# A change to a kernel

A Trainium2 kernel in raw Bass. Each change is traced through the code before it is run; then its result is given, and at the end why.

## The inputs

From the reference program:

~~~python
D_MODEL = 1024
BATCH = 1
SEQ = 512
DEPTH = 2
HEAD_DIM = 64
N_HEADS_A = 8
N_HEADS_B = 8
WIDTH_A = N_HEADS_A * HEAD_DIM
WIDTH_B = N_HEADS_B * HEAD_DIM
DILATED_CONFIGS = ((128, 1), (512, 4), (2048, 16))
SEG = 128
Q_BLOCK = 128
RET_HEADS = 4
RET_QK_DIM = D_MODEL // RET_HEADS
RET_V_DIM = 2 * D_MODEL // RET_HEADS
RET_CHUNK = 128
MLP_HIDDEN = 4 * D_MODEL
RMS_EPS = 1e-6
GN_EPS = 1e-6
EVEN_IN = 3 * WIDTH_A + 3 * WIDTH_B + N_HEADS_B
ODD_IN = 6 * D_MODEL
N_EVEN = (DEPTH + 1) // 2
N_ODD = DEPTH // 2
kernel_name = "hybrid_dilated_fox_retention_trunk"
_drawn_inputs = setup_inputs
def setup_inputs(seed: int = 0) -> dict:
    key = jax.random.key(seed)
    ks = jax.random.split(key, 12)
    f32 = jnp.float32
    out_scale = (2.0 * DEPTH) ** -0.5
    def dense(k, shape, fan_in, scale=1.0):
        return jax.random.normal(k, shape, f32) * (scale * fan_in ** -0.5)
    return {
        "x": jax.random.normal(ks[0], (BATCH, SEQ, D_MODEL), f32),
        "norm_mix_g": 1.0 + 0.02 * jax.random.normal(ks[1], (DEPTH, D_MODEL), f32),
        "norm_ffn_g": 1.0 + 0.02 * jax.random.normal(ks[2], (DEPTH, D_MODEL), f32),
        "even_w_in": dense(ks[3], (N_EVEN, D_MODEL, EVEN_IN), D_MODEL),
        "even_b_f": 2.0 + 0.5 * jax.random.normal(ks[4], (N_EVEN, N_HEADS_B), f32),
        "even_w_out": dense(ks[5], (N_EVEN, WIDTH_A + WIDTH_B, D_MODEL), WIDTH_A + WIDTH_B, out_scale),
        "odd_w_in": dense(ks[6], (N_ODD, D_MODEL, ODD_IN), D_MODEL),
        "odd_w_out": dense(ks[7], (N_ODD, 2 * D_MODEL, D_MODEL), 2 * D_MODEL, out_scale),
        "ffn_w_in": dense(ks[8], (DEPTH, D_MODEL, MLP_HIDDEN), D_MODEL),
        "ffn_w_out": dense(ks[9], (DEPTH, MLP_HIDDEN, D_MODEL), MLP_HIDDEN, out_scale),
        "final_g": 1.0 + 0.02 * jax.random.normal(ks[10], (D_MODEL,), f32),
    }
def setup_inputs(seed=0):
    import zlib
    import numpy as np
    out = dict(_drawn_inputs(seed))
    spreads = {}
    factors = {'norm_mix_g': 3.677, 'norm_ffn_g': 3.289, 'final_g': 2.927}
    for name, (base, spread) in spreads.items():
        noise = np.random.default_rng([zlib.crc32(name.encode()), seed]).standard_normal(out[name].shape)
        drawn = base * np.exp(spread * noise) if base else spread * noise
        out[name] = jnp.asarray(drawn.astype(out[name].dtype))
    for name, factor in factors.items():
        out[name] = (out[name] * factor).astype(out[name].dtype)
    return out
~~~

## The kernel

This version passes the check below. Parts that the changes do not touch are left out, as marked.

~~~python
from contextlib import ExitStack
import numpy as np
import concourse.bass as bass
from concourse import mybir
F32 = mybir.dt.float32
# ... lines 6 to 11 stand in the diff
S = 512
D = 1024
TT = S // P
KT = D // P
# ... lines 16 to 31 left out
FIRST = ((A11, B11), (A12, B21), (S1, T1), (S4, B22), (S2, T2), (S3, T3), (A22, T4))
# ... lines 33 to 45 left out
for _h in range(RH):
    SECTIONS += [("qk", _h), ("vg", _h)] + ([("out", _h // 2)] if _h % 2 else [])
SECTIONS += [("mlp", s) for s in range(2 * CHUNKS, 4 * CHUNKS)]
SECTION = {section: n for n, section in enumerate(SECTIONS)}
# ... lines 50 to 52 left out
def values_of(kind, n):
    if kind == "qk":
        return (0, 1, 2, 3) if n else (0, 1)
    return VALUES[{"mlp": n % 2, "vg": 0, "out": 1}[kind]]
def loads_of(kind, n):
    return (0, 1) if kind == "qk" else (B11, B21, "B12", B22)
USES = [(*section, v) for section in SECTIONS for v in values_of(*section)]
USE = {key: n for n, key in enumerate(USES)}
PRODUCT_KEYS = [(*section, v) for section in SECTIONS if section != ("qk", 0)
                for v in (QK_VALUES if section[0] == "qk" else values_of(*section))]
PRODUCT_COUNT = {key: n for n, key in enumerate(PRODUCT_KEYS)}
SUM_COUNT = {(section, v): 16 * n + 16 for v in (T1, T2, T3, T4)
             for n, section in enumerate(x for x in SECTIONS if x != ("qk", 0) and (x != ("qk", 2) or v in (T3, T4)))}
# ... lines 66 to 138 left out
E_PANELS = [("v", 0), ("qk", 0), ("qk", 1), ("qk", 2), ("v", 1), ("qk", 3), ("out", 0), ("out", 1)]
# ... lines 140 to 195 left out
def value_order(h):
    return (3, 2, 1, 0) if h % 2 else (0, 1, 2, 3)
def trunk(nc, x_in, norm_mix_g, norm_ffn_g, even_w_in, even_b_f, even_w_out, odd_w_in, odd_w_out,
# ... lines 199 to 207 left out
    with ExitStack() as ctx:
        def sb(name, shape, dt=F32):
            return ctx.enter_context(nc.sbuf_tensor(name, shape, dt))
        def sem(name):
            return ctx.enter_context(nc.semaphore(name))
# ... lines 213 to 216 left out
        x = sb("x", [P, TT, D])
        h_at = nc.sbuf_base
        hT = [sb(f"hT_{part}", [P, KT, S], F32R) for part in ("hi", "lo")]
        arena_r_at = nc.sbuf_base
        arena_r = sb("arena_r", [P, 16, S], F32R)
        gain_at = nc.sbuf_base
        gain = sb("gain", [P, D])
        arena_at = nc.sbuf_base
        arena = sb("arena", [P, 10752])
        x_q = nc.alloc_sbuf_tensor_at("x_q", [P, TT * D], F32R, offset=x_at)
        arena_q = nc.alloc_sbuf_tensor_at("arena_q", [P, 10752], F32R, offset=arena_at)
        arena_f = nc.alloc_sbuf_tensor_at("arena_f", [P, KT * NFOX], F32, offset=arena_r_at)
        gain_q = nc.alloc_sbuf_tensor_at("gain_q", [P, D], F32R, offset=gain_at)
        v_parts = nc.alloc_sbuf_tensor_at("v_parts", [P, TT, NFOX, 3 * HD], BF16, offset=x_at)
        v_rest = [nc.alloc_sbuf_tensor_at("v_rest_a", [P, S], F32, offset=arena_r_at + 12 * S * 4),
                  nc.alloc_sbuf_tensor_at("v_rest_f", [P, S], F32, offset=arena_at + 10240 * 4)]
        first_block = nc.alloc_sbuf_tensor_at("first_block", [P, P], F32, offset=arena_r_at + 6 * S * 4)
        o_odd = nc.alloc_sbuf_tensor_at("o_odd", [P, S], F32, offset=arena_r_at + 7 * S * 4)
        parts_r = nc.alloc_sbuf_tensor_at("parts_r", [P, 20 * P], F16, offset=arena_r_at + 13 * S * 4)
        parts_f = nc.alloc_sbuf_tensor_at("parts_f", [P, 20 * P], F16, offset=arena_at + 8960 * 4)
        parts_own = [nc.alloc_sbuf_tensor_at(f"parts_own{i}", [P, 20 * P], F16, offset=h_at + i * 5120) for i in range(2)]
        turned_main = nc.alloc_sbuf_tensor_at("turned_main", [P, 20 * P], F16, offset=arena_at + 6656 * 4)
        turned_own = [nc.alloc_sbuf_tensor_at(f"turned_own{i}", [P, 20 * P], F16, offset=h_at + (2 + i) * 5120)
                      for i in range(2)]
        w_slots.append(nc.alloc_sbuf_tensor_at("w_raw", [P, 2, 4, 512], F32R, offset=raw_at + 4 * 4096))
        h_ops = nc.alloc_sbuf_tensor_at("h_ops", [P, 8, 2, 4, 256], F32R, offset=h_at)
        h_f = nc.alloc_sbuf_tensor_at("h_f", [P, 16384], F32, offset=h_at)
        ident = sb("ident", [P, P])
        causal = sb("causal", [P, P])
        bias_f = sb("bias_f", [NFOX, 1])
# ... lines 247 to 262 left out
        ROWS = (slice(0, HD), slice(HD, P))
        prob = arena[:, 4096:6656].rearrange("p (s n) -> p s n", s=2)
        table = arena[:, 7936:8960].rearrange("p (s n) -> p s n", s=2)
        delta = arena[:, 8960:9472]
        lncount = arena[:, 9472:9984]
        o_sb = [arena[:, 10240:10752], o_odd[:, :]]
        gate = arena[0:NFOX, 4096:6144].rearrange("p (s n) -> p s n", s=4)
        negc = o_sb[0][0:NFOX, :]
        zeros = arena[:, 10496:10752].bitcast(BF16)
        gain_rows = arena[0:KT, 6144:6272]
        gain_cols = arena[:, 6272:6280]
        xn = arena[:, 4096:6144].rearrange("p (s n) -> p s n", s=2)
        junk = arena[:, 6656:7680]
        xn_start = h_f[:, 4096:6144].rearrange("p (s n) -> p s n", s=2)
        junk_start = arena[:, 8192:9216]
        xn_end = h_f[:, 12288:14336].rearrange("p (s n) -> p s n", s=2)
        xn_last = h_f[:, 8192:10240].rearrange("p (s n) -> p s n", s=2)
        junk_end = h_f[:, 14336:15360]
        raw = raw_tiles[:, 0:2, :].rearrange("p i (c e n) -> p (i c) e n", c=2, e=2)
        raws = [raw_tiles[:, i, :] for i in range(4)]
        hf = arena[:, 4096:8192].rearrange("p (k n) -> p k n", k=8)
        a_ring = [arena_q[:, o:o + 2048].rearrange("p (a k n) -> p a k n", a=2, k=4) for o in (8192, 0, 2048)]
        s_tmp = gain[:, :].rearrange("p (k n) -> p k n", k=4)
        LOW, HIGH = slice(0, 256), slice(256, 512)
        H_BLOCK = {A11: 0, A12: 1, A22: 3, S1: 4, S4: 5, S2: 6, S3: 7}
        H_BLOCK_A21 = 2
        def a_blocks(stage):
            first, second = hf[:, 0:4], hf[:, 4:8]
            if stage == "out":
                return {"11": y_even[:, :, LOW], "12": y_odd[:, :, LOW], "21": y_even[:, :, HIGH], "22": y_odd[:, :, HIGH]}
            if stage == "odd":
                return {i: arena[:, o:o + 1024].rearrange("p (k n) -> p k n", k=4)
# ... lines 295 to 331 left out
        qf = arena[:, 6144:8192].rearrange("p (w k n) -> p w k n", w=2, k=2)
        QK_SUMS = {h: {"X": (2, 3), "Y": 0, "Z": 1} if h == 2 else {"X": (0, 1), "Y": 2, "Z": 3} for h in range(1, RH)}
        att_parts = arena_q[:, 8192:10752].rearrange("p (a n) -> p a n", a=2)
# ... lines 335 to 340 stand in the diff
        out_ring = [[arena_q[:, o:o + 1024].rearrange("p (k n) -> p k n", k=4) for o in parts]
                    for parts in ((5120, 7168), (4096, 6144), (0, 1024))]
        rv_parts = [arena_q[:, o:o + 2048].rearrange("p (t n) -> p t n", t=TT) for o in (4096, 6144)]
        rv_f = arena[:, 6144:8192].rearrange("p (t n) -> p t n", t=TT)
        ATT_OFF = (0, 512, 896, 1152)
        QK_BANK = (2, 3, 0, 1)
        oT = [arena_r[:, 0:8, :], arena_r[:, 8:16, :]]
        bank = [ctx.enter_context(nc.psum_tensor(f"bank{i}", [P, 512], F32)) for i in range(5)]
# ... lines 349 to 371 left out
        x_landed = [sem(f"x_landed{t}") for t in range(TT)]
# ... lines 373 to 467 left out
        gn_ag = sem("gn_ag")
        gn_v = sem("gn_v")
        gn_r = sem("gn_r")
# ... lines 471 to 476 stand in the diff
        third_hi = sem("third_hi")
        third_lo = sem("third_lo")
        oa_hi = sem("oa_hi")
# ... lines 480 to 484 left out
        def _(sp):
            def load_x(t):
                sp.dma_start(x[:, t, :], x_tiles[t]).then_inc(x_landed[t], 16)
            def quarter(n, c, srcs):
                if n == 0:
                    pass
                else:
                    sp.wait_ge(lo_split, 4 * n + c - 3)
                for e, src in enumerate(srcs):
                    dst = raw[:, c, e, :]
                    if len(src.shape) == 3:
                        dst = dst.rearrange("p (w n) -> p w n", w=2)
                    sp.dma_start(dst, src).then_inc(raw_landed[c], 16)
# ... lines 498 to 521 left out
            with nc.allow_non_contiguous_dma(reason="eight biases, one a partition"):
                for dst, src in ((causal[:, :], c_causal), (delta, c_delta), (lncount, c_lncount),
                                 (bias_f[:, :], even_b_f.rearrange("a f -> f a"))):
                    sp.dma_start(dst, src).then_inc(const_landed, 16)
            sp.dma_start(wf[:, :, :], w_even[:, 6 * WA:6 * WA + NFOX].rearrange("(k p) n -> p k n", p=P)
                         ).then_inc(wf_landed, 16)
            def turn_parts(h):
                for units in TURNS:
                    sp.wait_ge(p_lo, 3 * h + units[-1] + 1)
                    if units[0] == 0 and h:
                        sp.wait_ge(pv_done, {13: 12, 14: 13, 15: 14}.get(h, h))
# ... lines 533 to 551 left out
            sp.wait_ge(pv_done, NHEAD)
            for t in range(TT):
                load_x(t)
            def split_done(key, half):
                sp.wait_ge(m_lo, split_count(*key, half))
            def added_by(section, values, half):
                for value in values:
                    sp.wait_ge(t_made[value][half], SUM_COUNT[section, value])
            def tile_free(key, half):
                kind, n, part = key
                if (kind, n) == ("mlp", 0):
                    tile = load_tile(key)
                    if tile < 2:
                        sp.wait_ge(lo_split, 4 * (PAN_O - 1) + 2 * tile + half + 1)
                    else:
                        sp.wait_ge(job_done, JOB_O - 4)
# ... lines 568 to 583 left out
            def block_in(key):
# ... lines 585 to 587 left out
                for half in range(2):
                    tile_free(key, half)
                    dst = raws[tile][:, 1024 * half:1024 * half + 1024].rearrange("p (k n) -> p k n", k=2)
                    if kind == "qk":
                        r0 = 512 * k + 256 * half
                        for kk in range(2):
                            src = w_odd[r0 + P * kk:r0 + P * kk + P, 0:2 * D].rearrange("p (w n) -> p w n", w=2)
                            sp.dma_start(dst[:, kk].rearrange("p (w n) -> p w n", w=2),
                                         src[:, :, 256 * n:256 * n + 256]).then_inc(m_landed[2 * tile + half], 16)
# ... lines 597 to 601 left out
                    elif kind == "vg":
                        w, r0, c0 = w_odd, 512 * k, 2 * D + 2 * D * c + 512 * n
                    else:
# ... lines 605 to 613 stand in the diff
            sp.wait_ge(tile_scaled, 1)
            sp.dma_start(out_tiles[token_tile(4, 2)][:, 512:D], xn_last[:, 0, 512:D]).then_inc(out_saved[0], 16)
            sp.wait_ge(first_done, 1)
            sp.dma_start(out_tiles[token_tile(4, 2)][:, 0:512], xn_last[:, 0, 0:512]).then_inc(out_saved[0], 16)
            sp.wait_ge(first_done, 2)
            sp.dma_start(out_tiles[token_tile(4, TT - 1)][:, 0:512], xn_last[:, 1, 0:512]).then_inc(out_saved[1], 16)
            sp.wait_ge(out_saved[0], 16 * 3)
            sp.wait_ge(out_saved[1], 16 * 3)
        @block.tensor
        def _(pe):
            def turn_xn(norm, t, blocks=range(2)):
                if norm or t:
                    pe.wait_ge(xn_ready, 4 * norm + t + 1)
                for b in blocks:
# ... lines 628 to 634 left out
                    dst = bank[4 + 2 * (t % 2) + b]
                    for k in range(4):
                        mm = pe.transpose(dst[:, P * k:P * k + P],
                                          xn_of(norm)[:, t % 2, P * (4 * b + k):P * (4 * b + k) + P], ident[:, :])
# ... lines 639 to 749 left out
            pe.transpose(bank[0][:, 0:KT], gain_rows, ident[0:KT, 0:KT]).then_inc(gain_turned, 1)
# ... lines 751 to 758 left out
            def scores_unit(h, u):
# ... lines 760 to 765 left out
                dst = bank[2 + q % 2]
# ... lines 767 to 929 left out
            def qk_part(h, q, part, tokens, waits):
                use = USE["qk", h, part]
                first = QK_BANK[q]
                for k in range(4):
                    if waits:
                        w_ready(use, k)
                    for i, (a, b) in enumerate(PASSES):
                        stat = w_slots[use_slot(use)][:, a, k, P * q:P * q + P]
                        if tokens is None:
                            mov, dst = h_ops[:, part:part + 3:2, b, k, :], bank[first][:, :].rearrange("p (t n) -> p t n", t=2)
                        else:
                            mov, dst = h_ops[:, part + 2 * tokens, b, k, :], bank[first][:, 256 * tokens:256 * tokens + 256]
# ... lines 942 to 964 left out
            def r_qk(h):
                for i, (op, value, to) in enumerate(QK_ORDER):
                    use = USE["qk", h, i // 2]
                    for m in range(2):
# ... lines 969 to 986 left out
                        if to == "X":
                            dst = bank[QK_SUMS[h]["X"][m]][:, 0:256]
                        else:
                            dst = bank[QK_SUMS[h][to]][:, 256 * m:256 * m + 256]
                        starts = i < 3 and (to == "X" or m == 0)
                        c = 256 * (i % 2) + P * m
                        for k in range(4):
                            for n, (p, q) in enumerate(PASSES):
                                mm = pe.matmul(dst, w_slots[use_slot(use)][:, p, k, c:c + P], h_ops[:, H_BLOCK[op], q, k, :],
# ... lines 996 to 998 left out
            def r_scores(h):
                for s in range(4):
# ... lines 1001 to 1004 left out
                    n = S - P * s
                    for k in range(2):
                        for i, (a, b) in enumerate(PASSES):
                            mm = pe.matmul(bank[s % 2][:, 0:n], rq_parts[:, a, 1, k, P * s:P * s + P],
                                           rq_parts[:, b, 0, k, S - n:S],
                                           start=(k == 0 and i == 0), stop=(k == 1 and i == 2))
                    mm.then_inc(rs_done, 1)
            def value_gate(h, i, tiles=range(2)):
                op, value = FIRST[i]
                use = USE["vg", h, value]
# ... lines 1015 to 1017 left out
                for b in tiles:
                    if i == 0 and h == 0:
                        pe.wait_ge(qk_lo, b + 1)
                    elif i == 0:
                        pe.wait_ge(qk_lo, QK_LO_BASE[h] + (4 + b if h == 2 else 2))
                    elif i == 1 and h == 0:
                        pe.wait_ge(h_copied, 16)
# ... lines 1025 to 1031 stand in the diff
                        pe.wait_ge(vg_copied[1], 2 * h + b + 1)
                    elif i == 4:
                        pe.wait_ge(vg_copied[0], 2 * h + b + 1)
                    elif i > 4:
# ... lines 1036 to 1041 left out
                                           w_slots[use_slot(use)][:, q, k, :],
                                           start=(i < 3 and k == 0 and n == 0), stop=(k == 3 and n == 2),
                                           skip_group_check=True)
                    mm.then_inc(p_done, 1)
# ... lines 1046 to 1052 stand in the diff
                    for i, (a, b) in enumerate(PASSES):
# ... lines 1054 to 1066 stand in the diff
                    mm = pe.transpose(bank[4 + t][:, P * k:P * k + P], y_sb[:, t, P * k:P * k + P], ident[:, :])
                mm.then_inc(yT_done, 1)
            TURNS = {(0, 0, 0): 3, (0, 0, 6): 2, (0, 1, 3): 1, (1, 0, 2): 0}
            def out_product(p, i, t):
# ... lines 1071 to 1077 left out
                elif i == 2:
                    pe.wait_ge(y_copied, 4 * h + 4)
# ... lines 1080 to 1083 left out
                for m, (k, n) in enumerate(order):
# ... lines 1085 to 1099 left out
                    operand = h_ops[:, H_BLOCK_A21, a] if (p, i) == (1, 5) else out_ring[i % 3][a]
# ... lines 1101 to 1108 left out
            for i in range(1, 7):
                value_gate(0, i)
            for t in value_order(0):
# ... lines 1112 to 1119 stand in the diff
                for i in range(1, 7):
                    value_gate(h, i)
                for t in value_order(h):
# ... lines 1123 to 1130 left out
        def _(act):
            def split(n, c, slot, first_job=None):
# ... lines 1133 to 1135 left out
                nc.scalar.activation(panel_quarter(slot, 0, c), raw[:, c], ACT.Copy).then_inc(hi_split, 1)
# ... lines 1137 to 1152 left out
            def half_sum(t):
                act.wait_ge(p_added, added(2 * CHUNKS - 1, 5, t - 2))
                act.wait_ge(ss_ready, 16 + TT - 2)
                if t == TT - 1:
                    act.wait_ge(half_square, 1)
                    act.wait_ge(var_ready, 17)
                column = slice(4, 5) if t == 2 else slice(0, 1)
                nc.scalar.activation(junk_end[:, 512:D], x[:, token_tile(4, t), 512:D], ACT.Square,
                                     accum_out=ssum[:, column]).then_inc(half_square, 1)
            def second_half_sum():
                act.wait_ge(p_added, added(2 * CHUNKS - 1, 6, 0))
                act.wait_ge(ss_ready, 16 + TT - 2)
                nc.scalar.activation(junk_end[:, 0:512], x[:, token_tile(4, 2), 0:512], ACT.Square,
                                     accum_out=ssum[:, 2:3]).then_inc(ss_ready, 1)
            def last_square(cols):
                tile, low = token_tile(4, TT - 1), cols == LOW
                act.wait_ge(ss_ready, 16 + TT - 1)
# ... lines 1170 to 1174 left out
                done = nc.scalar.activation(junk_end[:, cols], x[:, tile, cols], ACT.Square,
                                            accum_out=ssum[:, 1:2] if low else ssum[:, TT - 1:TT])
                done.then_inc(half_square if low else ss_ready, 1)
            def scaled_half(t):
# ... lines 1179 to 1181 left out
                nc.scalar.activation(half, half, ACT.Copy, scale=rstd[:, t:t + 1]).then_inc(tile_scaled if t == 2 else last_half, 1)
            def hT_parts(norm, t, blocks=range(2)):
                for b in blocks:
                    act.wait_ge(xnT_done, 8 * norm + 2 * t + b + 1)
                    c = P * token_tile(norm, t)
                    nc.scalar.activation(hT[0][:, 4 * b:4 * b + 4, c:c + P],
                                         bank[4 + 2 * (t % 2) + b][:, :].rearrange("p (k n) -> p k n", k=4),
                                         ACT.Copy).then_inc(hT_hi, 1)
            def turned_hi(norm, t, b):
                tile = token_tile(norm, t)
                c = P * (tile % 2)
                nc.scalar.activation(h_ops[:, 2 * (tile // 2) + b, 0, :, c:c + P],
                                     bank[4 + 2 * (t % 2) + b][:, :].rearrange("p (k n) -> p k n", k=4),
                                     ACT.Copy).then_inc(hT_hi, 1)
            def h_parts(norm, t):
                for b in range(2):
                    act.wait_ge(xnT_done, 8 * norm + 2 * t + b + 1)
                    src = bank[4 + 2 * (t % 2) + b][:, :].rearrange("p (k n) -> p k n", k=4)
# ... lines 1200 to 1203 left out
                    nc.scalar.activation(f32_block(norm, t, b), src, ACT.Copy).then_inc(h_copied, 1)
            def h_sum_hi(norm, op):
                act.wait_ge(s_made, sums_of(norm) + (S1, S2, S4, S3).index(op) + 1)
                nc.scalar.activation(h_ops[:, H_BLOCK[op], 0], a_source("odd" if norm in (2, 3) else 0, op),
                                     ACT.Copy).then_inc(hs_hi, 1)
            def use_hi(key, half):
# ... lines 1210 to 1218 left out
                nc.scalar.activation(w_flat(use_slot(use), 0, half), raws[tile][:, 1024 * half:1024 * half + 1024],
                                     ACT.Copy).then_inc(m_hi, 1)
# ... lines 1221 to 1223 left out
            def qk_value_hi(n, value):
# ... lines 1225 to 1227 left out
                src = raws[tile].rearrange("p (k n) -> p k n", k=4)[:, :, cols]
                dst = w_slots[use_slot(use)][:, 0, :, 256 * (i % 2):256 * (i % 2) + 256]
                for half in range(2):
# ... lines 1231 to 1236 left out
                    if value == T4:
                        k = slice(2 * half, 2 * half + 2)
                        nc.scalar.activation(dst[:, k], src[:, k], ACT.Copy).then_inc(m_hi, 1)
                if value != T4:
                    nc.scalar.activation(dst, src, ACT.Copy).then_inc(m_hi, 1)
# ... lines 1242 to 1246 left out
            def part_copy(g, n, b):
# ... lines 1248 to 1255 left out
                nc.scalar.activation(hidden_part(j, b, tokens), pair_of(first, b), ACT.Copy).then_inc(part_copied[n], 1)
# ... lines 1257 to 1272 left out
            def operand_hi(g, i):
# ... lines 1274 to 1282 left out
                nc.scalar.activation(a_ring[a_slot(g, i)][:, 0], a_source(1, op), ACT.Copy).then_inc(a_hi, 1)
            def mlp(g):
# ... lines 1285 to 1349 left out
                else:
# ... lines 1351 to 1360 left out
                    act.dma_start(out_tiles[token_tile(4, TT - 1)][:, 512:D], xn_last[:, 1, 512:D]).then_inc(out_saved[1], 16)
# ... lines 1362 to 1387 left out
            act.dma_start(ident[:, :], c_ident).then_inc(ident_landed, 16)
# ... lines 1389 to 1404 left out
            nc.scalar.activation(wf_stack[:, :, 0:32].rearrange("p k (a n) -> p k a n", a=4),
                                 wf.rearrange("p k (a n) -> p k a n", a=1).to_broadcast([P, KT, 4, NFOX]),
                                 ACT.Copy).then_inc(wf_hi, 1)
# ... lines 1408 to 1416 left out
            def output_hi(pair):
                act.wait_ge(oT_done, pair + 1)
                nc.scalar.activation(oT[0][:, pair, :], bank[7][:, :], ACT.Copy, scale=P_SCALE ** -1).then_inc(oT_hi, 1)
            def parts_hi(g, u):
# ... lines 1421 to 1424 left out
                nc.scalar.activation(hi_of(g, u), prob[:, g % 2, o:o + n], ACT.Copy, scale=P_SCALE).then_inc(p_hi, 1)
# ... lines 1426 to 1443 left out
            def value_second(j):
                q = value_count(j) % 4
                act.wait_ge(value_rest, value_count(j) + 1)
                nc.scalar.activation(v_parts[:, q, :, 2 * HD:3 * HD], v_rest[j // 17].rearrange("p (h n) -> p h n", h=NFOX),
                                     ACT.Copy).then_inc(value_mid, 1)
            for n, (kind, i) in enumerate(E_PANELS):
                for q in range(4):
# ... lines 1451 to 1459 left out
                    if kind == "v":
# ... lines 1461 to 1465 left out
                        nc.scalar.activation(v_parts[:, q, :, HD:2 * HD], bank[e_bank(j)][:, :].rearrange("p (h n) -> p h n", h=NFOX),
                                             ACT.Copy).then_inc(aev, 1)
                    if kind == "qk":
# ... lines 1469 to 1472 left out
                        st, src = pair % 2, bank[j % 2]
# ... lines 1474 to 1485 left out
                if n == 0:
                    act.wait_ge(job_done, GATE_JOB + 1)
                    nc.scalar.activation(gate[:, 2, :], bank[GATE_JOB % 2][32:GATE_COLS, :], ACT.Copy
# ... lines 1489 to 1504 left out
            def qk_copy(h, n):
                sums, value = QK_SUMS[h], (B11, T1, T2)[n]
                if n == 1:
                    act.wait_ge(p_done, product_done(("qk", h, value)))
                    nc.scalar.activation(qf[:, 1, :, HIGH], bank[sums["Y"]][:, :].rearrange("p (k n) -> p k n", k=2),
                                         ACT.Copy).then_inc(qk_copied[1], 1)
                    return
                for m in range(2):
                    act.wait_ge(p_done, product_done(("qk", h, value), m))
                    nc.scalar.activation(qf[:, n // 2, m, LOW], bank[sums["X"][m]][:, 0:256], ACT.Copy,
                                         scale=-1.0 if n else 1.0).then_inc(qk_copied[n], 1)
            def qk_part_hi(h, part):
                act.wait_ge(qk_summed, 4 * (h - 1) + (1, 2, 4)[part])
                w, tokens = ((0, LOW), (1, LOW), (1, HIGH))[part]
                nc.scalar.activation(rq_parts[:, 0, w, :, tokens], qf[:, w, :, tokens], ACT.Copy).then_inc(qk_hi, 1)
            def qk_last_hi(h, m):
                act.wait_ge(p_done, product_done(("qk", h, T4), m))
                nc.scalar.activation(rq_parts[:, 0, 0, m, HIGH], bank[QK_SUMS[h]["X"][m]][:, 0:256], ACT.Copy).then_inc(qk_hi, 1)
# ... lines 1523 to 1527 left out
            def r_qk_hi(h, q):
                act.wait_ge(qk_done, 4 * h + q + 1)
                src = bank[QK_BANK[q]]
                nc.scalar.activation(rq_parts[:, 0, q // 2, q % 2, :], src[:, :], ACT.Copy).then_inc(qk_hi, 1)
            def r_att_hi(h, s):
                o, n = ATT_OFF[s], S - P * s
                act.wait_ge(att_prod, 4 * h + s + 1)
                nc.scalar.activation(att_parts[:, 0, o:o + n], att_tmp[:, s % 2, 0:n], ACT.Copy).then_inc(att_hi, 1)
            def r_scale(h, t):
                n = value_order(h).index(t)
                act.wait_ge(gn_r, 4 * h + n + 1)
                act.wait_ge(y_part, 4 * h + n + 1)
# ... lines 1540 to 1552 stand in the diff
                    act.wait_ge(ro_done, 4 * h + 2)
# ... lines 1554 to 1560 stand in the diff
                    act.wait_ge(y_copied, 4 * h + {A11: 0, A12: 4, A22: 2}[op])
                else:
                    act.wait_ge(os_made, 4 * p + (S1, S2, S4, S3).index(op) + 1)
                nc.scalar.activation(out_ring[i % 3][0], a_source("out", op), ACT.Copy).then_inc(oa_hi, 1)
            def third_part_hi():
                act.wait_ge(third_made, 1)
                act.wait_ge(qk_done, 4)
                nc.scalar.activation(h_ops[:, H_BLOCK_A21, 0], third_tmp, ACT.Copy).then_inc(third_hi, 1)
            def vg_copy(h, n, b):
                act.wait_ge(p_done, use_done(USE["vg", h, FIRST[(0, 2, 3)[n]][1]], b))
# ... lines 1571 to 1576 left out
                dst, first = ((rv_f[:, b, :], 2), (y_sb[:, 2 + b, :], 0), (y_sb[:, b, :], 0))[n]
                nc.scalar.activation(dst, bank[first + b][:, :], ACT.Copy).then_inc(vg_copied[n], 1)
            def r_v_hi(h, t):
                if t < 2:
                    act.wait_ge(vg_summed, 6 * h + t + 1)
                    src = rv_f[:, t, :]
                else:
                    act.wait_ge(p_done, use_done(USE["vg", h, T4], t - 2))
                    src = bank[t][:, :]
                nc.scalar.activation(rv_parts[0][:, t, :], src, ACT.Copy).then_inc(v_hi, 1)
            def gate_silu(h, t):
                act.wait_ge(vg_summed, 6 * h + 2 + t + 1)
                nc.scalar.activation(y_sb[:, t, :], y_sb[:, t, :], ACT.Silu).then_inc(g_ready, 1)
            def r_head(h):
                vg = [("vg", h, v) for _, v in FIRST]
                if h == 0:
                    h_sum_hi(2, S1)
                    use_hi_both(vg[0])
                    for q, op in enumerate((S4, S2, S3)):
                        r_qk_hi(0, q)
                        h_sum_hi(2, op)
                    r_qk_hi(0, 3)
                    use_hi_both(vg[1])
# ... lines 1600 to 1607 stand in the diff
                    qk_copy(h, 2)
# ... lines 1609 to 1624 stand in the diff
                vg_copy(h, 0, 0)
                vg_copy(h, 0, 1)
                use_hi_both(vg[3])
                r_v_hi(h, 0)
                r_v_hi(h, 1)
                use_hi(vg[4], 0)
                vg_copy(h, 1, 0)
                use_hi(vg[4], 1)
                vg_copy(h, 1, 1)
                use_hi_both(vg[5])
# ... lines 1635 to 1638 left out
                use_hi_both(vg[6])
# ... lines 1640 to 1657 left out
            def r_out(p):
# ... lines 1659 to 1661 left out
                r_scale(h, 3)
                r_scale(h, 2)
                turned_copy(h, 0)
                turned_copy(h, 1)
                r_scale(h, 1)
                out_operand_hi(p, 1)
                turned_copy(h, 2)
                r_scale(h, 0)
                turned_copy(h, 3)
# ... lines 1671 to 1693 left out
        def _(dve):
# ... lines 1695 to 1736 left out
            def joined_variance(part):
# ... lines 1738 to 1741 left out
                dve.wait_ge(ss_ready, 16 + TT - 1)
# ... lines 1743 to 1745 left out
            def last_variance(part):
# ... lines 1747 to 1753 left out
                else:
                    dve.wait_ge(ss_ready, 16 + TT)
                dve.wait_ge(sum_joined, part + 1)
                own = ssum[:, 1:2] if part == 1 else ssum[:, TT - 1:TT]
                dst, done = (ssum[:, 0:1], sum_joined) if part == 1 else (var[:, TT - 1:TT], var_ready)
# ... lines 1759 to 1890 left out
            def query_lo(j, head):
                st, src = (2 * E_PANELS[5][1] + (j - e_first_job(5)) // 2) % 2, bank[j % 2]
                own = ROWS[head]
                done = nc.vector.scalar_tensor_tensor(
# ... lines 1895 to 1930 left out
            for n, (kind, i) in enumerate(E_PANELS):
                for q in range(4):
# ... lines 1933 to 1945 left out
                    if kind == "qk":
                        pair, which = 2 * i + q // 2, (q + (n == LAST_PANEL)) % 2
                        dve.wait_ge(aev, e_aev(j))
                        st, src = pair % 2, bank[j % 2]
# ... lines 1950 to 2190 left out
            def qk_value_lo(n, value):
                i = QK_VALUES.index(value)
                use, (tile, cols) = USE["qk", n, i // 2], qk_source(n, value)
                src = raws[tile].rearrange("p (k n) -> p k n", k=4)[:, :, cols]
                hi, lo = (w_slots[use_slot(use)][:, a, :, 256 * (i % 2):256 * (i % 2) + 256] for a in range(2))
                for half in range(2):
                    k = slice(2 * half, 2 * half + 2) if value == T4 else slice(0, 4)
                    if half == 0 or value == T4:
                        dve.wait_ge(m_hi, 2 * use + i % 2 + half + 1)
                        nc.vector.tensor_tensor(lo[:, k], src[:, k], hi[:, k].bitcast(F32), ALU.subtract).then_inc(m_lo, 1)
            def qk_made_here(value):
                (to, to_cols), (of, of_cols) = qk_source(2, B11), qk_source(2, "B12" if value == T1 else B22)
                dve.wait_ge(m_lo, split_count("qk", 2, B11 if value == T1 else T1, 1))
                for half in range(2):
                    dve.wait_ge(m_landed[2 * of + half], LANDED["qk", 2, 0 if value == T1 else 1])
                    k = slice(2 * half, 2 * half + 2)
# ... lines 2207 to 2228 left out
            def r_qk_lo(h, q):
                dve.wait_ge(qk_hi, 4 * h + q + 1)
                src = bank[QK_BANK[q]]
                hi, lo = (rq_parts[:, a, q // 2, q % 2, :] for a in range(2))
                nc.vector.tensor_tensor(lo, src[:, :], hi.bitcast(F32), ALU.subtract).then_inc(qk_lo, 1)
            def att_product(h, s):
                n = S - P * s
                if s == 0:
                    dve.wait_ge(decay_landed[h % 2], 16 * (h // 2) + 16)
# ... lines 2238 to 2244 stand in the diff
                    dve.wait_ge(att_ready, 4 * h)
                dve.wait_ge(rs_done, 4 * h + s + 1)
                nc.vector.tensor_tensor(att_tmp[:, s % 2, 0:n], bank[s % 2][:, 0:n], decay[h % 2][:, 0:n],
                                        ALU.mult).then_inc(att_prod, 1)
            def att_low(h, s):
                o, n = ATT_OFF[s], S - P * s
# ... lines 2251 to 2253 left out
            def r_norm(h):
# ... lines 2255 to 2264 left out
                for t in range(4):
# ... lines 2266 to 2276 left out
                    nc.vector.scalar_tensor_tensor(out=y_sb[:, t, :], in0=bank[4 + t][:, :], scalar=gn_mv[:, t, 0:1],
                                                   in1=y_sb[:, t, :], op0=ALU.subtract,
                                                   op1=ALU.mult).then_inc(y_part, 1)
            def out_stats(h, n):
                dve.wait_ge(ro_done, 4 * h + n + 1)
                t = value_order(h)[n]
                nc.vector.bn_stats(gn_stats[:, t, :], bank[4 + t][:, :]).then_inc(gn_st, 1)
            def out_spread(h, n):
                dve.wait_ge(gn_st, 4 * h + n + 1)
                t = value_order(h)[n]
# ... lines 2287 to 2289 left out
            def out_gated(h, n):
                t = value_order(h)[n]
                dve.wait_ge(g_ready, 4 * h + 4)
                nc.vector.scalar_tensor_tensor(out=y_sb[:, t, :], in0=bank[4 + t][:, :], scalar=gn_mv[:, t, 0:1],
                                               in1=y_sb[:, t, :], op0=ALU.subtract,
                                               op1=ALU.mult).then_inc(y_part, 1)
            def out_sum(p, which):
                a, h = a_blocks("out"), 2 * p + 1
                if which == S1:
                    dve.wait_ge(y_copied, 4 * h + 2)
# ... lines 2300 to 2311 left out
            def third_sum():
                a, h = a_blocks("out"), RH - 2
                dve.wait_ge(y_copied, 4 * h + 4)
# ... lines 2315 to 2334 left out
            def vg_sum(h, n, b):
                dve.wait_ge(vg_copied[(0, 2, 1)[n]], 2 * h + b + 1)
                dve.wait_ge(p_done, use_done(USE["vg", h, FIRST[(1, 4, 5)[n]][1]], b))
# ... lines 2338 to 2340 left out
            def r_v_lo(h, t):
                dve.wait_ge(v_hi, 4 * h + t + 1)
                src = rv_f[:, t, :] if t < 2 else bank[t][:, :]
                nc.vector.tensor_tensor(rv_parts[1][:, t, :], src, rv_parts[0][:, t, :].bitcast(F32),
                                        ALU.subtract).then_inc(v_lo, 1)
            def r_head(h):
                vg = [("vg", h, v) for _, v in FIRST]
# ... lines 2348 to 2513 left out
        def _(pool):
            nc.gpsimd.memset(arena[:, 10496:10752], 0.0).then_inc(zeros_made, 1)
# ... lines 2516 to 2555 left out
            def mask(h, tb, dst=None):
                own = table[:, h % 2, P * tb:P * tb + P]
                nc.gpsimd.tensor_tensor(own if dst is None else dst, own, causal[:, :], ALU.add).then_inc(mask_made, 1)
# ... lines 2559 to 2633 left out
            def add_tile(value, half, dst, src):
                part = slice(1024 * half, 1024 * half + 1024)
                pool.dma_start(raws[dst][:, part], raws[src][:, part], accum_op=ALU.add).then_inc(t_made[value][half], 16)
# ... lines 2637 to 2702 left out
            pool.dma_start(decay[0], c_decay[:, 0, :]).then_inc(decay_landed[0], 16)
            def gn_inv_std(h):
                for n, t in enumerate(value_order(h)):
# ... lines 2706 to 2711 stand in the diff
                    pool.wait_ge(hs_lo, 8)
                    pool.dma_start(decay[1], c_decay[:, 1, :]).then_inc(decay_landed[1], 16)
                for value in (T3, T2, T4):
                    weight_sum("vg", h, value)
                if h % 2 == 0:
# ... lines 2717 to 2722 stand in the diff
                weight_sum("out", h // 2, T3)
                weight_sum("out", h // 2, T2)
                weight_sum("out", h // 2, T4)
# ... lines 2726 to 2737 left out
def constants():
    p = np.arange(P)[:, None]
    j = np.arange(S)[None, :]
    eye = np.eye(P, dtype=np.float32)
    causal = np.where(np.arange(P)[None, :] > p, NEG, 0.0).astype(np.float32)
    dist = p + (S - P) - j
# ... lines 2744 to 2751 left out
def kernel(**inputs):
# ... lines 2753 to 2760 left out
    args.append(nc.dram_tensor("out_0", (1, S, D), F32, kind="ExternalOutput").ap())
    negc_dram = nc.dram_tensor("negc_dram", (NFOX, S), F32, kind="Internal").ap()
# ... lines 2763 to 2765 left out
~~~

## The check

Each version is built for the chip and then run in the instruction-level simulator with its race detector on. The run must end, and the outputs must be finite and agree with the reference within bounds. A version can fail by a data race, a semaphore race, a deadlock, NaN or inf, wrong values, a read of memory that it has not written, or a refusal by the build. The simulator fills memory that was never written with NaN and refuses most reads of bytes that still belong to an earlier tile. The race detector takes semaphore waits and drains, with what follows from them, as order. Queue order serves between TensorE's matmuls and transposes, except in the row-tile case below; on another engine it does not order a compute instruction's write after an earlier compute instruction's read, whatever the distance. It also counts as data races, when nothing orders them, two engines on one PSUM bank and 32-partition quadrant, reads included; two matmuls from different row tiles of one tiling mode into one bank and quadrant; and two Pool instructions in which different Q7 cores both read or both write the same 16 partitions, the cores being counted from each operand's start partition. A wait on an engine's compute instruction covers its earlier compute instructions. Most reads of SBUF or PSUM bytes last written under another tensor's name are refused, padding included.

## Change 1, to the kernel above

~~~diff
--- before.py
+++ after.py
@@ -6,6 +6,7 @@
 F32R = mybir.dt.float32r
 BF16 = mybir.dt.bfloat16
 F16 = mybir.dt.float16
+U16 = mybir.dt.uint16
 ALU = mybir.AluOpType
 ACT = mybir.ActivationFunctionType
 P = 128
@@ -335,6 +336,10 @@
         att_tmp = arena[:, 0:1024].rearrange("p (s n) -> p s n", s=2)
         y_sb = arena[:, 0:2048].rearrange("p (t n) -> p t n", t=TT)
         decay = (arena[:, 2048:2560], gain[:, 0:512])
+        y_words = arena[:, 0:2048].bitcast(U16).rearrange("p (t k n e) -> p t k n e", t=TT, k=4, e=2)
+        y_planes = arena[:, 2048:4096].bitcast(U16).rearrange("p (e k t n) -> p e k t n", e=2, k=4, t=TT)
+        even_words = arena[:, 2048:4096].bitcast(U16).rearrange("p (k n e) -> p k n e", k=4, e=2)
+        y_turned = h_f[:, 2048 * H_BLOCK_A21:2048 * H_BLOCK_A21 + 2048].bitcast(U16).rearrange("p (e k n) -> p e k n", e=2, k=4)
         y_even = arena[:, 2048:4096].rearrange("p (k n) -> p k n", k=4)
         y_odd = arena[:, 8192:10240].rearrange("p (k n) -> p k n", k=4)
         third_tmp = arena[:, 0:1024].rearrange("p (k n) -> p k n", k=4)
@@ -471,6 +476,8 @@
         y_part = sem("y_part")
         y_ready = sem("y_ready")
         yT_done = sem("yT_done")
+        y_parted = sem("y_parted")
+        y_landed = sem("y_landed")
         y_copied = sem("y_copied")
         os_made = sem("os_made")
         third_made = sem("third_made")
@@ -605,9 +612,15 @@
                         w, r0, c0 = w_oout, 1024 * n + 512 * k, 512 * c
                     src = w[r0 + 256 * half:r0 + 256 * half + 256, c0:c0 + 512].rearrange("(k p) n -> p k n", p=P)
                     sp.dma_start(dst, src).then_inc(m_landed[2 * tile + half], 16)
+            def turn_even(h):
+                sp.wait_ge(y_parted, 8 * (h // 2) + 8)
+                sp.dma_start_transpose(y_turned.rearrange("p e k (t n) -> p (e k t) n", n=P),
+                                       arena[:, 2048:4096].bitcast(U16)).then_inc(y_landed, 16)
             for section in SECTIONS:
                 for part in loads_of(*section):
                     block_in((*section, part))
+                if section in (("vg", 1), ("vg", 3)):
+                    turn_even(section[1] - 1)
             for t in range(2):
                 sp.wait_ge(xn_ready, 16 + 2 * t + 1)
                 sp.dma_start(out_tiles[token_tile(4, t)], xn_end[:, t, :]).then_inc(out_saved[t], 16)
@@ -1025,7 +1038,7 @@
                     elif i == 1 and h == 2:
                         pe.wait_ge(o_added, out_added(0, 2, b))
                     elif i == 1:
-                        pe.wait_ge(y_copied, 4 * (h - 1) + b + 1)
+                        pe.wait_ge(y_part, 4 * (h - 1) + b + 1)
                     elif i == 2:
                         pe.wait_ge(att_prod, 4 * h + 4)
                     elif i == 3:
@@ -1046,7 +1059,7 @@
             def r_values(h, t):
                 pe.wait_ge(att_ready, 4 * h + t + 1)
                 if h % 2 and t >= 2:
-                    pe.wait_ge(y_copied, 4 * (h - 1) + t + 1)
+                    pe.wait_ge(y_part, 4 * (h - 1) + t + 1)
                 for s in range(t + 1):
                     pe.wait_ge(v_lo, 4 * h + s + 1)
                     o = ATT_OFF[s] + P * (t - s)
@@ -1054,13 +1067,6 @@
                         mm = pe.matmul(bank[4 + t][:, :], att_parts[:, a, o:o + P], rv_parts[b][:, s, :],
                                        start=(s == 0 and i == 0), stop=(s == t and i == 2))
                 mm.then_inc(ro_done, 1)
-            def r_turn(h):
-                for k in range(4):
-                    for t in range(4):
-                        if k == 0:
-                            pe.wait_ge(y_ready, 4 * h + t + 1)
-                        mm = pe.transpose(bank[4 + k][:, P * t:P * t + P], y_sb[:, t, P * k:P * k + P], ident[:, :])
-                    mm.then_inc(yT_done, 1)
             def turn_tile(h, t):
                 pe.wait_ge(y_ready, 4 * h + 3 - t + 1)
                 for k in range(4):
@@ -1112,8 +1118,6 @@
                 r_values(0, t)
             for h in range(1, RH):
                 r_qk(h)
-                if h % 2:
-                    r_turn(h - 1)
                 value_gate(h, 0, (0,))
                 r_scores(h)
                 value_gate(h, 0, (1,))
@@ -1540,13 +1544,15 @@
                 nc.scalar.activation(y_sb[:, t, :], y_sb[:, t, :], ACT.Copy,
                                      scale=gn_rstd[:, t:t + 1]).then_inc(y_ready, 1)
             def turned_copy(h, n):
-                act.wait_ge(yT_done, 4 * h + n + 1)
-                if h % 2 == 0:
-                    dst, src = y_even[:, n, :], bank[4 + n][:, :]
-                else:
-                    t = value_order(h)[n]
-                    dst, src = y_odd[:, :, P * t:P * t + P], bank[4 + t][:, :].rearrange("p (k n) -> p k n", k=4)
+                act.wait_ge(yT_done, 4 * (h // 2) + n + 1)
+                t = value_order(h)[n]
+                dst, src = y_odd[:, :, P * t:P * t + P], bank[4 + t][:, :].rearrange("p (k n) -> p k n", k=4)
                 nc.scalar.activation(dst, src, ACT.Copy).then_inc(y_copied, 1)
+            def joined_words(h):
+                act.wait_ge(y_landed, 16 * (h // 2) + 16)
+                for e in range(2):
+                    for k in (slice(0, 2), slice(2, 4)):
+                        nc.scalar.activation(even_words[:, k, :, e], y_turned[:, e, k, :], ACT.Copy).then_inc(y_copied, 1)
             def out_operand_hi(p, i):
                 op, h = SECOND[i][0], 2 * p + 1
                 if i == 0:
@@ -1554,7 +1560,7 @@
                 elif i == 1:
                     act.wait_ge(ro_done, 4 * h + 4)
                 elif i == 2:
-                    act.wait_ge(yT_done, 4 * h + 4)
+                    act.wait_ge(yT_done, 4 * (h // 2) + 4)
                 else:
                     act.wait_ge(p_done, use_done(USE["out", p, SECOND[i - 3][1]]))
                 if op in (A11, A12, A22):
@@ -1600,8 +1606,8 @@
                 else:
                     qk_early(h)
                     if h % 2:
-                        r_scale(h - 1, 0)
-                        r_scale(h - 1, 1)
+                        for t in range(TT):
+                            r_scale(h - 1, t)
                     qk_copy(h, 1)
                     qk_value_hi(h, T3)
                     qk_part_hi(h, 0)
@@ -1609,16 +1615,12 @@
                     qk_value_hi(h, T4)
                     use_hi_both(vg[0])
                     qk_part_hi(h, 1)
-                    if h % 2:
-                        r_scale(h - 1, 2)
-                        r_scale(h - 1, 3)
                     qk_part_hi(h, 2)
                     qk_last_hi(h, 0)
                     qk_last_hi(h, 1)
                     use_hi_both(vg[1])
                     if h % 2:
-                        for n in range(4):
-                            turned_copy(h - 1, n)
+                        joined_words(h - 1)
                 for n in range(4):
                     r_att_hi(h, n)
                 use_hi_both(vg[2])
@@ -2238,7 +2240,7 @@
                 if s == 0 and h == 0:
                     dve.wait_ge(hs_lo, 8)
                 if s == 0 and h % 2:
-                    dve.wait_ge(yT_done, 4 * (h - 1) + 4)
+                    dve.wait_ge(y_parted, 8 * (h // 2) + 8)
                 if s >= 2:
                     dve.wait_ge(att_ready, 4 * h + s - 1)
                 elif h:
@@ -2706,6 +2708,10 @@
                     pool.wait_ge(gn_v, 4 * h + n + 1)
                     nc.gpsimd.tensor_tensor(gn_rstd[:, t:t + 1], gn_var[:, t:t + 1], half_neg[:, :],
                                             ALU.pow).then_inc(gn_r, 1)
+            def part_words(h, t):
+                pool.wait_ge(y_ready, 4 * h + min(t + 2, TT))
+                for e in range(2):
+                    nc.gpsimd.tensor_copy(y_planes[:, e, :, t, :], y_words[:, t, :, :, e]).then_inc(y_parted, 1)
             for h in range(RH):
                 weight_sum("vg", h, T1)
                 if h == 0:
@@ -2717,6 +2723,8 @@
                     for value in (T1, T3, T2, T4):
                         qk_weight_sum(h + 1, value)
                     gn_inv_std(h)
+                    for t in range(TT):
+                        part_words(h, t)
                     continue
                 weight_sum("out", h // 2, T1)
                 gn_inv_std(h)
~~~

### Trace

1. Hunks in order.
 - Adds dtype `U16`.
 - Adds views `y_words` (arena 0:2048), `y_planes` and `even_words` (arena 2048:4096), and `y_turned` (h_f 4096:6144, as `H_BLOCK_A21` is 2).
 - Adds semaphores `y_parted` and `y_landed`.
 - SP: `turn_even`, a DMA transpose after sections ("vg",1) and ("vg",3).
 - PE: `value_gate` i==1 and `r_values` wait on `y_part` instead of `y_copied`; `r_turn` and its call go.
 - ACT: `turned_copy` serves odd heads only, with `yT_done` renumbered; `joined_words` is new; all four `r_scale(h-1, t)` run early; `out_operand_hi` i==2 is renumbered.
 - DVE: `att_product` waits on `y_parted`.
 - Pool: `part_words` is added after `gn_inv_std` on even heads.

2. Shapes. arena 0:2048 as U16 is 4096 elements = 4·4·128·2 (t,k,n,e). `y_planes` is 2·4·4·128 = 4096. `y_turned` is 2·4·512 = 4096, regrouped as 32 blocks of 128. Block index is e·16+k·4+t on both sides, so out[p, block, n] = in[n, block·128+p], which is half e of y[token 128t+n, feature 128k+p]. `even_words[:, k, :, e]` puts it at column 128t+n of block k. That equals what the old `r_turn` gave: `bank[4 + k][:, P*t:...]` into `y_even[:, k, :]`. Layout matches.

3. Are the halfwords carried exactly? Pool `tensor_copy` and ACT `Copy` take U16 to U16. The Trainium skill (ScalarE activation page) gives fp32 internal compute; 0..65535 is exact in fp32, and as integers no pattern is NaN. Scale is left at its default. Outputs are in SBUF, so the 4-byte PSUM write rule does not enter. The bits survive.

4. Is the transpose legal? The Trainium skill's DMA page asks for HWDGE, an SBUF destination, a 2-byte dtype, partitions in multiples of 16, and 32-byte alignment. SP, SBUF, U16, 128 partitions; the destination's relative start is 16384 bytes into h_f and each block is 256 bytes. It names bf16/fp16 as examples of 2-byte types, which leaves some builder risk for U16. The same page warns of two transpose streams in flight; only SP issues one in the printed code, and the two issues are far apart.

5. `y_parted` counts: two per t, four t, so 8 after head 0 and 16 after head 2. `8 * (h // 2) + 8` gives 8 for h = 0, 1 and 16 for h = 2, 3. `y_landed`: 16 and 32 against `16 * (h // 2) + 16`. The second transpose follows `y_ready` of head 2, which ACT makes after its wait on 16. No wait can be met by the wrong increment.

6. `yT_done` now has only `turn_tile`, four per odd head: 1..4 for h=1, 5..8 for h=3. `4 * (h // 2) + n + 1` gives the same. `out_operand_hi` i==2 asks 4 or 8. Any `yT_done` wait in unprinted lines cannot be judged. `y_copied` still rises four per head: `joined_words` makes 2·2 = 4. A11 at h=1 waits for 4, all of `y_even`; at h=3 for 12. `third_sum` asks 4·2+4 = 12, met after head 2's words.

7. `part_words` reads `y_sb[:, t]` after `y_ready` 4h+min(t+2,4): 2, 3, 4, 4 for h=0. Even order is 0,1,2,3, so each tile is scaled. All Pool operands start at partition 0, so the Q7 cores keep their own partitions, and the two e writes have disjoint bytes.

8. Could `y_planes` overwrite something live? `decay[0]` is arena 2048:2560. DVE reads it in `att_product(0, s)`, before its `y_part`; ACT waits on that and gives `y_ready`; Pool waits on that. For head 2, ACT's reads of `y_even` for pair 0 precede its `y_ready`, and DVE's earlier work is covered through `y_part`. Ordered in the printed lines.

9. Does the `y_turned` write meet readers of `h_ops` block 2? `qk_part` reads blocks 0,2 and 1,3 for head 0 only; `H_BLOCK` has no 2. PE did that before head 0's `ro_done`, which leads through DVE, ACT and Pool to SP. `third_part_hi` rewrites the block under the name h_ops after `third_made`, which follows `y_copied` 12, past all of `joined_words(2)`. The block is then read under h_ops. `y_turned` is written and read as h_f. Names agree.

10. Removed order: `r_turn` read `y_sb` before `att_tmp` (arena 0:1024) could be written. `att_product(h, 0)` now waits all of `y_parted`, so Pool's reads are over. Later `vg_copy` writes to `y_sb` follow `r_att_hi`, hence `att_prod`. The replacement also covers tiles 2 and 3.

11. `even_words` overwrites the transpose's source; `act.wait_ge(y_landed, ...)` takes the full count, so the DMA has read everything.

12. PSUM: with no turn, banks 4..7 hold `r_values(h-1)` until DVE's `scalar_tensor_tensor` reads `bank[4 + t]` and increments `y_part`. `value_gate` i==1 waits 4(h-1)+b+1, which frees bank 4+b; `r_values` t=2, 3 waits 4(h-1)+3 and +4, freeing banks 6 and 7. The destination line of `value_gate` is left out, but the old wait on `y_copied` b+1 freed bank 4+b likewise. `bn_stats` precedes `y_part` on DVE. Banks 4 and 5 at t<2 follow the value-gate sums. No collision appears.

13. Deadlock? Pool in head 0: vg sums, `qk_weight_sum(1, ...)`, `gn_inv_std(0)`, then blocks on `y_ready`. ACT reaches it after `qk_early(1)`, needing `gn_r` (just made) and `y_part`, whose four increments come from one DVE loop. All QK sums precede Pool's block; vg 1's T1 sum comes after, used at `vg[2]`, later on ACT than `joined_words`.

14. SP blocks on `y_parted` only after vg 1's loads. Those need tiles freed by vg 0 and qk 1 splits, which ACT makes before `use_hi_both(vg[0])`; `joined_words` comes after `use_hi_both(vg[1])`. ACT thus waits for `y_landed` with those loads able to finish. The out 0 loads held behind are needed later. DVE, waiting in `att_product(1, 0)`, holds nothing that `y_ready` needs; its qk 1 splits feed the attention scores it then waits for. Exact tile assignment is left out, but no cycle shows.

15. Weighing: counts, layout, names and order close in the printed lines. The riskiest new access is the DMA transpose from arena 2048:4096 into h_f block 2, closed by `sp.wait_ge(y_parted, 8 * (h // 2) + 8)` before it and the `y_landed` wait after. Residual risk is the builder's view of U16 with the 3-D output, and unprinted waits. The forecast is a pass.

Verdict before the run: it passes the check (chance of passing: 77 in 100).

### Result

The version passed the check.

## Why change 1 passed

A near version read memory that it had not written, or went out of bounds:

~~~text
RuntimeError: Attempt to read data for sbuf tensor y_words_65 (id: 32) accessed memory that's potentially conflicting with
  - arena (line 211, 
~~~

From that version to this one:

~~~diff
--- before.py
+++ after.py
@@ -240,8 +240,4 @@
         turned_own = [nc.alloc_sbuf_tensor_at(f"turned_own{i}", [P, 20 * P], F16, offset=h_at + (2 + i) * 5120)
                       for i in range(2)]
-        y_words = nc.alloc_sbuf_tensor_at("y_words", [P, TT, 4, P, 2], U16, offset=arena_at)
-        y_planes = nc.alloc_sbuf_tensor_at("y_planes", [P, 2, 4, TT, P], U16, offset=arena_at + 2048 * 4)
-        even_words = nc.alloc_sbuf_tensor_at("even_words", [P, 4, S, 2], U16, offset=arena_at + 2048 * 4)
-        y_turned = nc.alloc_sbuf_tensor_at("y_turned", [P, 2, 4, S], U16, offset=h_at + 2 * 2048 * 4)
         w_slots.append(nc.alloc_sbuf_tensor_at("w_raw", [P, 2, 4, 512], F32R, offset=raw_at + 4 * 4096))
         h_ops = nc.alloc_sbuf_tensor_at("h_ops", [P, 8, 2, 4, 256], F32R, offset=h_at)
@@ -341,4 +337,8 @@
         y_sb = arena[:, 0:2048].rearrange("p (t n) -> p t n", t=TT)
         decay = (arena[:, 2048:2560], gain[:, 0:512])
+        y_words = arena[:, 0:2048].bitcast(U16).rearrange("p (t k n e) -> p t k n e", t=TT, k=4, e=2)
+        y_planes = arena[:, 2048:4096].bitcast(U16).rearrange("p (e k t n) -> p e k t n", e=2, k=4, t=TT)
+        even_words = arena[:, 2048:4096].bitcast(U16).rearrange("p (k n e) -> p k n e", k=4, e=2)
+        y_turned = h_f[:, 2048 * H_BLOCK_A21:2048 * H_BLOCK_A21 + 2048].bitcast(U16).rearrange("p (e k n) -> p e k n", e=2, k=4)
         y_even = arena[:, 2048:4096].rearrange("p (k n) -> p k n", k=4)
         y_odd = arena[:, 8192:10240].rearrange("p (k n) -> p k n", k=4)
@@ -616,5 +616,5 @@
                 sp.wait_ge(y_parted, 8 * (h // 2) + 8)
                 sp.dma_start_transpose(y_turned.rearrange("p e k (t n) -> p (e k t) n", n=P),
-                                       y_planes.rearrange("p e k t n -> p (e k t n)")).then_inc(y_landed, 16)
+                                       arena[:, 2048:4096].bitcast(U16)).then_inc(y_landed, 16)
             for section in SECTIONS:
                 for part in loads_of(*section):
~~~

The easiest place to break is the name under which the halfwords are read. `r_scale` writes the scaled tiles through `y_sb`, a slice of `arena`. Pool reads the same bytes in `part_words`. The line that keeps this right is `y_words = arena[:, 0:2048].bitcast(U16)...`: a bitcast view still belongs to `arena`. `y_planes` and `even_words` likewise stay in `arena`, and `y_even` later reads them there; `y_turned` is written and read inside `h_f`.

The near version allocated these four with `nc.alloc_sbuf_tensor_at` at the same offsets. Its message names a read of `y_words_65` that conflicts with `arena`. The deciding rule comes from the check's statement, and the message confirms it here: most reads of bytes last written under another tensor's name are refused, even where the address and the ordering are right. The message shows only the first refusal. That `y_even`'s read of `even_words` would be refused next in that version is likely, not run.

The order also holds. `sp.wait_ge(y_parted, 8 * (h // 2) + 8)` asks 8 and 16, exactly two copies for each of four tiles. `act.wait_ge(y_landed, 16 * (h // 2) + 16)` keeps `joined_words` from overwriting the transpose's source too early.

On a chip. No chip run of this version is shown, and a pass in the simulator leaves that open.

The trace in hindsight. The forecast was right. Steps 2 and 5 hold: the index map returns each halfword to its place in `y_even`, and the counts 8, 16 and 16, 32 match the increments. The name rule is tested only in step 9, for block 2 (`h_f` against `h_ops`); for `y_words` against `y_sb`, the pair behind the near version's refusal, the trace only lists arena views in step 1. Steps 6, 8, 12 and 14 rested partly on left-out lines: other `yT_done` waits, reads of `y_even`, the `value_gate` destination and tile assignment. The result settles these in the simulator, and the builder's acceptance of the U16 transpose from step 4.

To carry over. When a change reinterprets live SBUF bytes at another dtype, check that the new operand is a bitcast view of the tensor that last wrote them, not a separate allocation at the same offset.
